# A change to a kernel

A Trainium2 kernel in raw Bass. Each change is traced through the code before it is run; then its result is given, and at the end why.

## The inputs

From the reference program:

~~~python
D_MODEL = 1024
BATCH = 1
SEQ = 512
DEPTH = 2
DEC_BATCH = 8
DEC_SEQ = 1
PAST_LEN = 2048
PAGE_SIZE = 128
N_A = DEPTH // 2
N_B = DEPTH - N_A
MIX_W = D_MODEL
MEM_W = D_MODEL // 4
TOK_W = MIX_W - MEM_W
H_A = 6
DH_A = TOK_W // H_A
H_B = 6
DV_B = TOK_W // H_B
DQK_B = DV_B // 2
H_M = 4
DH_M = MEM_W // H_M
N_MEM = 256
CHUNK = 128
Q_BLOCK = 128
N_GROUPS = 4
EXP_PER_GROUP = 4
N_EXPERTS = N_GROUPS * EXP_PER_GROUP
TOP_K_IN_GROUP = 2
D_EXPERT = D_MODEL // 4
ALPHA = (2.0 * DEPTH) ** 0.25
BETA = (8.0 * DEPTH) ** -0.25
LN_EPS = 1e-5
F32 = jnp.float32
A_SPLITS = (TOK_W, TOK_W, TOK_W, TOK_W, H_A, H_A, MEM_W)
B_SPLITS = (2 * H_B * DQK_B, MEM_W)
KV_SPLITS = (2 * H_B * DQK_B, H_B * DV_B)
A_IN = sum(A_SPLITS)
B_IN = sum(B_SPLITS)
KV_W = sum(KV_SPLITS)
kernel_name = 'yoco_mlstm_diffattn_hmoe_step'
~~~

The reference program's inputs, by name, type and shape:

~~~text
x_prompt: float32 [1, 512, 1024]
x_sample: float32 [8, 1, 1024]
mem_prompt: float32 [1, 256, 1024]
cache_mem_k: float32 [2, 8, 256, 4, 64]
cache_mem_v: float32 [2, 8, 256, 4, 64]
state_mlstm_C: float32 [1, 8, 6, 128, 128]
state_mlstm_n: float32 [1, 8, 6, 128]
state_mlstm_m: float32 [1, 8, 6]
cache_k: float32 [160, 128, 2, 6, 64]
cache_v: float32 [160, 128, 6, 128]
page_table: int32 [8, 16]
w_in_a: float32 [1, 1024, 3340]
b_igate: float32 [1, 6]
b_fgate: float32 [1, 6]
w_in_b: float32 [1, 1024, 1024]
lambda_qk: float32 [1, 4, 64]
subln_g: float32 [1, 128]
w_kv_shared: float32 [1024, 1536]
w_mem_kv: float32 [2, 1024, 512]
w_out: float32 [2, 1024, 1024]
ln_mix_g: float32 [2, 1024]
ln_mix_b: float32 [2, 1024]
ln_ffn_g: float32 [2, 1024]
ln_ffn_b: float32 [2, 1024]
w_group: float32 [2, 1024, 4]
b_group: float32 [2, 4]
w_router: float32 [2, 1024, 16]
b_router: float32 [2, 16]
w_e1: float32 [2, 16, 1024, 256]
w_e3: float32 [2, 16, 1024, 256]
w_e2: float32 [2, 16, 256, 1024]
~~~

## The kernel

This version passes the check below. Parts that the changes do not touch are left out, as marked.

~~~python
from contextlib import ExitStack
import numpy as np
import concourse.bass as bass
import concourse.mybir as mybir
F32 = mybir.dt.float32
I32 = mybir.dt.int32
U32 = mybir.dt.uint32
ALU = mybir.AluOpType
ACT = mybir.ActivationFunctionType
AX = mybir.AxisListType
P = 128
D = 1024
KC = D // P
SEQ = 512
NB = 8
TOK = SEQ + NB
HALF = TOK // 2
PT = SEQ // P
NT = PT + 1
H = 6
HM = 4
DM = 64
NMEM = 256
MT = NMEM // P
TOKW = 768
QSCALE = float(P) ** -0.5
# ... lines 27 to 92 left out
    def link(self, eng, ins):
        self.n += 1
        ins.then_inc(self.sem, 1)
        eng.wait_ge(self.sem, self.n)
def build(nc, I, O, stop=None):
    ctx = ExitStack()
    with ctx:
# ... lines 100 to 109 left out
        XT = sb("XT", [P, KC, TOK])
        CAT = sb("CAT", [P, KC, TOK])
        MEMKT = sb("MEMKT", [P, 2, MT, NMEM])
        MEMV = sb("MEMV", [P, 2, MT, NMEM])
        MQ = sb("MQ", [P, MT, TOK])
# ... lines 115 to 128 left out
        out_done = sem("out_done")
# ... lines 130 to 133 left out
        stores = [0]
        def store(eng, dst, src):
            stores[0] += 1
            eng.dma_start(dst, src).then_inc(out_done, 16)
# ... lines 138 to 140 left out
            for u in units:
                u["n"] = units_done[0]
                units_done[0] += 1
                evac[u["by"]] += 1
                u["emptied"] = evac[u["by"]]
            return units
        def bank_of(u):
            return PB[u["n"] % 4]
        def quarter_outs(width, dsts, funcs):
            return [(lambda b, j=j: b[32 * j:32 * j + NB, 0:width // 4], dsts[j], funcs[j]) for j in range(4)]
        def natural_unit(slab_n, t, outs, by, col=0, width=512, src=XT):
            r = rows(t)
            return dict(slab=slab_n, m=r, w=width, by=by, quarters=t == PT,
                        lhsT=lambda w, k: src[:, k, t * P:t * P + r],
                        rhs=lambda w, k: w[:, k, col:col + width], outs=outs)
        XS = nc.dram_tensor("XS", (ROWS, D), F32, kind="Internal").ap()
        YS = nc.dram_tensor("YS", (ROWS, D), F32, kind="Internal").ap()
        lent = []
        def sem_a(name):
            lent.append(nc.alloc_semaphore(name))
            return lent[-1]
        WHR = 6
        wh_in = [sem_a(f"wh_in{i}") for i in range(WHR)]
        x_in = [sem_a("x_in0"), sem_a("x_in1")]
        wg_in, consts_in, small_in, mem_in, rest_in = (sem_a(n) for n in ("wg_in", "consts_in", "small_in", "mem_in", "rest_in"))
        xs_zero, mk_done, mk_evac = sem_a("xs_zero"), sem_a("mk_done"), sem_a("mk_evac")
# ... lines 167 to 172 stand in the diff
        state_in = [sem_a("state_in0"), sem_a("state_in1")]
        state_out = [sem_a("state_out0"), sem_a("state_out1")]
        vs_out, vb_in, cb_new = sem_a("vs_out"), sem_a("vb_in"), sem_a("cb_new")
        norm_in, prod_ready, qc_ready, sm_out, ns_ready = (sem_a(n) for n in ("norm_in", "prod_ready", "qc_ready", "sm_out", "ns_ready"))
        WH = at("WH", 0, [P, WHR, KC, 256])
        QK = at("QK", 49152, [P, 2 * H, TOK])
        V1 = at("V1", 74112, [P, NT, H, P + 1])
        SO = at("SO", 89600, [P, NT, TOKW])
        MEMT = at("MEMT", 104960, [P, KC, NMEM])
        DEC = at("DEC", 113152, [P, 1280])
        IG = at("IG", 118272, [H, TOK])
        FG = at("FG", 120352, [H, TOK])
        GC = at("GC", 122432, [H, SEQ])
        ROWM = at("ROWM", 124480, [H, SEQ])
        SRC = at("SRC", 126528, [H, SEQ])
        ROWA = at("ROWA", 128576, [H, TOK])
        DG = at("DG", 130656, [H, 3 * H * NB + H])
        COLS = at("COLS", 131264, [P, 2, PT, H])
        WS = at("WS", 131456, [P, PT, H])
        SBC = at("SBC", 131552, [P, 3, H, NB])
        SR = at("SR", 132128, [H, 3, NB])
        SLM = at("SLM", 132224, [H, 2, NB])
        DEN = at("DEN", 132288, [P, 2, PT])
        PR = at("PR", 132320, [P, 2, NB])
        WG = at("WG", 132384, [P, KC, 2 * H])
        SMP = at("SMP", 132768, [P, H, 5, NB])
        MB = at("MB", 133728, [P, SEQ])
        cat_all = CAT[:, :, :].rearrange("p k n -> p (k n)")
        ZERO = cat_all[:, 4 * TOK:4 * TOK + D]
        MKN = cat_all[:, H * TOK:H * TOK + 4 * NMEM].rearrange("p (l t n) -> p l t n", l=2, t=MT)[:, 0]
# ... lines 203 to 205 left out
        CB = xspare[:, 1536:3584].rearrange("p (s b d) -> p s b d", s=2, b=NB)
        VB = xspare[:, 3584:4608].rearrange("p (b d) -> p b d", b=NB)
        SW = xspare[:, 4608:4608 + 8 * H * NB].rearrange("p (s h b) -> p s h b", s=8, h=H)
# ... lines 209 to 243 left out
        def sample_unit(n, dsts, func, bank):
            return [dict(slab=n, m=NB, w=256, by="act", bank=bank, quarters=True,
                         lhsT=lambda w, k: XT[:, k, SEQ:TOK], rhs=lambda w, k: w[:, k, :],
# ... lines 247 to 251 left out
        def mem_units(c, banks):
            dst = (MKN, MEMV[:, 0, :, :])[c]
# ... lines 254 to 275 left out
        for u in order:
            u["prev"] = on_bank.get(u["bank"])
# ... lines 278 to 289 left out
        with nc.Block() as block:
            @block.sync
            def _(sp):
# ... lines 293 to 297 left out
                def state(h):
                    if h >= 2:
                        sp.wait_ge(state_out[h % 2], 16 * (h // 2))
                    sp.dma_start(CB[:, h % 2, :, :], I["C"][:, :, h, :].rearrange("b p d -> p b d")).then_inc(state_in[h % 2], 16)
                def state_back(h):
                    sp.wait_ge(cb_new, h + 1)
                    sp.dma_start(O["C_s"][:, :, h, :].rearrange("b p d -> p b d"), CB[:, h % 2, :, :]).then_inc(state_out[h % 2], 16)
                def maxima(h):
                    sp.dma_start(MB[:, :], MROWS[h:h + 1, :].broadcast_to([P, SEQ])).then_inc(mb_in, 16)
# ... lines 307 to 310 left out
                def values(h):
                    if h > 0:
                        sp.wait_ge(cb_new, h)
                    sp.dma_start(VB[:, :, :].rearrange("p b d -> p (b d)"), VROWS[h:h + 1, :].broadcast_to([P, NB * P])).then_inc(vb_in, 16)
# ... lines 315 to 321 left out
                sp.dma_start(SW[:, 0, :, :], I["nT"]).then_inc(norm_in, 16)
# ... lines 323 to 328 left out
                maxima(0)
                weights(4)
                weights(5)
                values_back(0)
                values(0)
                sp.dma_start(MEMT[:, :, :], I["memT"]).then_inc(mem_in, 16)
                sp.dma_start(WR[:, :, :, :], I["w_r"]).then_inc(rest_in, 16)
                sp.dma_start(PG[:, :], I["pages"]).then_inc(rest_in, 16)
                sp.wait_ge(gates_d, 1)
                store(sp, O["m_p"], ROWA[:, SEQ - 1:SEQ])
                store(sp, O["m_s"], SLM[:, 1, :])
                for h in range(H):
                    if h + 1 < H:
                        sp.wait_ge(e_ready, h + 1)
                        maxima(h + 1)
                    if h > 0:
                        state_back(h - 1)
                        values(h)
                    for n in (WHR + 2 * h, WHR + 2 * h + 1):
                        if n < NWH:
                            weights(n)
                    if 0 < h and h + 1 < H:
                        state(h + 1)
                    if h in (1, 3):
                        values_back((h + 1) // 2)
                sp.wait_ge(ns_ready, H)
# ... lines 355 to 369 stand in the diff
                    for u in units:
                        if u["prev"] is not None:
                            pe.wait_ge(*emptied(u["prev"]))
                        if u.get("gates"):
                            pe.wait_ge(wg_in, 16)
                            for k in range(KC):
                                if k % 4 == 0:
                                    pe.wait_ge(x_in[k // 4], 16)
                                for j in range(4):
                                    last = nc.tensor.matmul(PB[u["bank"]][32 * j:32 * j + H, 0:HALF], WG[:, k, H * (j // 2):H * (j // 2) + H],
                                                            XT[:, k, (j % 2) * HALF:(j % 2 + 1) * HALF], start=(k == 0), stop=(k == KC - 1))
                            last.then_inc(proj_done, 1)
                            continue
                        n = u["slab"]
                        pe.wait_ge(wh_in[n % WHR], 16 * (n // WHR + 1))
                        w = wh(n)
                        for k in range(KC):
                            if u.get("quarters"):
                                for j in range(4):
                                    last = nc.tensor.matmul(PB[u["bank"]][32 * j:32 * j + NB, 0:64], u["lhsT"](w, k), u["rhs"](w, k)[:, j * 64:(j + 1) * 64],
                                                            start=(k == 0), stop=(k == KC - 1))
                                continue
                            last = nc.tensor.matmul(PB[u["bank"]][:, 0:u["w"]], u["lhsT"](w, k), u["rhs"](w, k),
                                                    start=(k == 0), stop=(k == KC - 1))
                        last.then_inc(proj_done, 1)
                def turned_keys():
                    for t in range(MT):
                        pe.wait_ge(*emptied(after_num[5][t]))
                    for a in range(MT):
                        for t in range(MT):
                            last = nc.tensor.transpose(PB[4][:, (a * MT + t) * P:(a * MT + t + 1) * P], MKN[:, t, a * P:(a + 1) * P], ident)
# ... lines 401 to 414 left out
                for h in range(H):
# ... lines 416 to 427 left out
                    else:
                        pe.wait_ge(sm_out, h)
# ... lines 430 to 458 left out
                    for b in range(NB):
                        last = nc.tensor.matmul(SMALLS[:, 4 * NB + b:4 * NB + b + 1], CB[:, h % 2, b, :],
# ... lines 461 to 469 left out
            def _(act):
# ... lines 471 to 500 left out
                for h in range(H):
# ... lines 502 to 509 left out
                    nc.scalar.activation(CN[:, h, :], PB[7][:, 0:P + 1], ACT.Copy, scale=QSCALE).then_inc(cn_out, 1)
# ... lines 511 to 517 left out
                    nc.scalar.activation(CAT[:, h, 0:SEQ], PB[6][:, :], ACT.Copy).then_inc(tokt_out, 1)
# ... lines 519 to 521 left out
            def _(dve):
                def link(ins):
                    dve_chain.link(dve, ins)
                ttt, tsc, stt = nc.vector.tensor_tensor, nc.vector.tensor_scalar, nc.vector.scalar_tensor_tensor
# ... lines 526 to 541 left out
                link(stt(FG[:, :], FG[:, :], 0.0, ROWA[:, :], ALU.min, ALU.subtract))
                link(nc.vector.tensor_tensor_scan(GC[:, :], FG[:, 0:SEQ], SRC[:, :], 0.0, ALU.add, ALU.add))
                link(ttt(SRC[:, :], IG[:, 0:SEQ], GC[:, :], ALU.subtract))
# ... lines 545 to 547 left out
                ttt(ROWA[:, 0:SEQ], GC[:, :], ROWM[:, :], ALU.add).then_inc(gates_c, 1)
                empty(first_v[1:2])
                link(ttt(SLM[:, 0, :], FG[:, SEQ:TOK], SMALL[0:H, 2:2 + NB], ALU.add))
                link(ttt(SLM[:, 1, :], SLM[:, 0, :], IG[:, SEQ:TOK], ALU.max))
                ttt(SR[:, 0, :], SLM[:, 0, :], SLM[:, 1, :], ALU.subtract)
                ttt(SR[:, 1, :], IG[:, SEQ:TOK], SLM[:, 1, :], ALU.subtract).then_inc(gates_c, 1)
# ... lines 554 to 556 left out
                for q in range(3):
                    ttt(DG[:, q * H * NB:(q + 1) * H * NB].rearrange("p (h b) -> p h b", h=H),
                        SR[:, q:q + 1, :].broadcast_to([H, H, NB]),
                        const("ident", 0, H, 0, H).unsqueeze(2).broadcast_to([H, H, NB]), ALU.mult)
# ... lines 561 to 563 left out
                nc.vector.tensor_copy(SBC[:, :, :, :].rearrange("p q h b -> p (q h b)"), PB[7][:, 64:64 + 3 * H * NB])
                link(nc.vector.tensor_copy(COLS[:, :, :, :].rearrange("p q j h -> p (q j h)"), PB[7][:, 0:2 * PT * H]))
                ttt(WS[:, :, :], COLS[:, 0, :, :], PB[7][:, 64 + 3 * H * NB:64 + 3 * H * NB + H].unsqueeze(1).broadcast_to([P, PT, H]),
# ... lines 567 to 569 left out
                prev, new, floor = SBC[:, 0, :, :], SBC[:, 1, :, :], SBC[:, 2, :, :]
                nT, n_new, kd, qk, den, rden, unused, acc = (SW[:, i, :, :] for i in range(8))
# ... lines 572 to 576 left out
                def products(h):
# ... lines 578 to 580 left out
                    q8, k8 = QK[:, h, SEQ:TOK], QK[:, H + h, SEQ:TOK]
                    if h > 0:
                        dve.wait_ge(qc_ready, h)
                    ttt(PR[:, 0, :], q8, k8, ALU.mult)
                    ttt(PR[:, 1, :], q8, nT[:, h, :], ALU.mult).then_inc(prod_ready, 1)
                    stt(kd[:, h, :], k8, QSCALE, new[:, h, :], ALU.mult, ALU.mult)
                    link(ttt(n_new[:, h, :], prev[:, h, :], nT[:, h, :], ALU.mult))
                    ttt(n_new[:, h, :], n_new[:, h, :], kd[:, h, :], ALU.add).then_inc(ns_ready, 1)
                    dve.wait_ge(ns_ready, h + 1)
                def update(h):
                    new_c = CB[:, h % 2, :, :]
                    link(ttt(new_c, new_c, prev[:, h, :].unsqueeze(2).broadcast_to([P, NB, P]), ALU.mult))
                    dve.wait_ge(vb_in, 16 * (h + 1))
                    link(ttt(VB[:, :, :], VB[:, :, :], kd[:, h, :].unsqueeze(2).broadcast_to([P, NB, P]), ALU.mult))
                    ttt(new_c, new_c, VB[:, :, :], ALU.add).then_inc(cb_new, 1)
                exponents(0)
                for h in range(H):
                    dve.wait_ge(exp_done, h + 1)
                    for j in range(PT):
                        last = ttt(decay(j)[:, 0:P], decay(j)[:, 0:P], const("upper"), ALU.mult)
                    link(last)
                    dve.wait_ge(qk_ready, h + 1)
                    for j in range(PT):
                        last = stt(decay(j), qk_bank(j), QSCALE, decay(j), ALU.mult, ALU.mult)
                    last.then_inc(p_ready, 1)
                    products(h)
                    if h > 0:
                        update(h - 1)
                    empty(before_num[h])
                    dve.wait_ge(num_ready, h + 1)
                    nc.vector.tensor_copy(DEN[:, 0, 0:3], PB[4][:, P:P + 2 * (P + 1) + 1:P + 1])
                    link(nc.vector.tensor_copy(DEN[:, 0, 3:4], PB[5][:, P:P + 1]))
                    link(stt(DEN[:, 0, :], DEN[:, 0, :], -1.0, DEN[:, 0, :], ALU.mult, ALU.max))
                    link(ttt(DEN[:, 0, :], DEN[:, 0, :], COLS[:, 1, :, h], ALU.max))
                    link(nc.vector.reciprocal(DEN[:, 1, :], DEN[:, 0, :]))
                    for u in before_num[2 * (h // 2)]:
                        dve.wait_ge(*emptied(u))
                    for i in range(PT):
                        last = stt(SO[:, i, h * P:(h + 1) * P], num_of(i)[:, 0:P], DEN[:, 1, i:i + 1], SO[:, i, h * P:(h + 1) * P],
                                   ALU.mult, ALU.mult)
                    last.then_inc(tok_ready, 1)
                    if h + 1 < H:
                        exponents(h + 1)
# ... lines 624 to 642 stand in the diff
                pool.wait_ge(wh_in[1], 16)
                for g in range(ROWS // P):
                    pool.dma_start(XS[g * P:(g + 1) * P, :], ZERO).then_inc(xs_zero, 16)
                for g in range(NG, ROWS // P):
                    pool.dma_start(YS[g * P:(g + 1) * P, :], ZERO).then_inc(xs_zero, 16)
                pool.wait_ge(xs_zero, 16 * (2 * (ROWS // P) - NG))
        xres_in = sem("xres_in")
        ms_ready, ms_max, ms_exp, ms_norm = sem("ms_ready"), sem("ms_max"), sem("ms_exp"), sem("ms_norm")
        mt_ready, mt_out, mo_ready, mo_out = sem("mt_ready"), sem("mt_out"), sem("mo_ready"), sem("mo_out")
        cm_in, qm_ready = sem("cm_in"), sem("qm_ready")
        ss_ready, ss_max, ss_exp = sem("ss_ready"), sem("ss_max"), sem("ss_exp")
        st2_ready, st2_out, so_ready, so_diag, sf_ready = (
            sem(n) for n in ("st2_ready", "st2_out", "so_ready", "so_diag", "sf_ready"))
        def memory_attention(l):
            with ExitStack() as st:
                PM = sb(f"PM{l}", [P, 2, PT, NMEM], c=st)
                PMT = sb(f"PMT{l}", [P, 2, MT, SEQ], c=st)
                MX = sb(f"MX{l}", [P, 2, 3, PT], c=st)
                QM = sb(f"QM{l}", [P, MT, NB, 32], c=st)
                CMK = sb(f"CMK{l}", [P, NB, MT, NMEM], c=st)
                CMV = sb(f"CMV{l}", [P, NB, MT, NMEM], c=st)
                PSM = sb(f"PSM{l}", [P, 2, NMEM], c=st)
                PST = sb(f"PST{l}", [P, 2, MT * P], c=st)
                OM = sb(f"OM{l}", [P, 2, NMEM], c=st)
                SX = sb(f"SX{l}", [P, 2, 4], c=st)
                b4, b2 = HM * l, 2 * l
                def score_bank(hh, t):
                    return PB[2 * (hh % 2) + t // 2][:, (t % 2) * NMEM:(t % 2 + 1) * NMEM]
                def head_rows(hh):
                    return slice(DM * (hh % 2), DM * (hh % 2) + DM)
# ... lines 673 to 681 stand in the diff
                            sp.dma_start(X[0:NB, PT, :], I["xs"]).then_inc(xres_in, 16)
                    @block.tensor
                    def _(pe):
                        def scores(hh):
                            if hh >= 2:
                                pe.wait_ge(ms_exp, b4 + hh - 1)
                            for t in range(PT):
                                last = nc.tensor.matmul(score_bank(hh, t), MQ[head_rows(hh), hh // 2, t * P:(t + 1) * P],
                                                        MEMKT[head_rows(hh), l, hh // 2, :], start=True, stop=True)
                            last.then_inc(ms_ready, 1)
                        def sample_scores():
                            pe.wait_ge(cm_in, 32 * (l + 1))
                            pe.wait_ge(qm_ready, l + 1)
                            pe.wait_ge(ms_exp, b4 + HM)
                            for g in range(2):
                                for a in range(MT):
                                    for j in range(4):
                                        last = nc.tensor.matmul(PB[2 * g][32 * j:32 * j + 32, 0:NMEM], QM[:, a, 4 * g + j, :],
                                                                CMK[:, 4 * g + j, a, :], start=(a == 0), stop=(a == MT - 1))
                                last.then_inc(ss_ready, 1)
                        scores(0)
                        scores(1)
                        for hh in range(HM):
                            pe.wait_ge(ms_norm, b4 + hh + 1)
                            if hh > 0:
                                pe.wait_ge(mt_out, 2 * (b4 + hh))
# ... lines 708 to 719 left out
                            for m in range(MT):
                                last = nc.tensor.matmul(PB[6 + hh % 2][head_rows(hh), :], MEMV[:, l, m, hh * DM:(hh + 1) * DM],
# ... lines 722 to 730 left out
                            pe.wait_ge(st2_out, b2 + g + 1)
                            for m in range(MT):
                                for j in range(4):
                                    last = nc.tensor.matmul(PB[6 + g][32 * j:32 * j + 32, 0:NMEM],
                                                            PST[:, g, m * P + 32 * j:m * P + 32 * j + 32], CMV[:, 4 * g + j, m, :],
                                                            start=(m == 0), stop=(m == MT - 1))
                            last.then_inc(so_ready, 1)
                        for g in range(2):
                            pe.wait_ge(so_diag, b2 + g + 1)
                            for a in range(MT):
                                last = nc.tensor.matmul(PB[1 + 2 * g][:, a * 4:a * 4 + 4], OM[:, g, a * P:(a + 1) * P],
                                                        const("group_of"), start=True, stop=True)
                            last.then_inc(sf_ready, 1)
                    @block.scalar
                    def _(act):
                        def exponentials(hh):
                            act.wait_ge(ms_max, b4 + hh + 1)
                            for t in range(PT):
                                last = nc.scalar.activation(PM[:, hh % 2, t, :], score_bank(hh, t), ACT.Exp, scale=SSCALE,
                                                            bias=MX[:, hh % 2, 0, t:t + 1], accum_out=MX[:, hh % 2, 1, t:t + 1])
                            last.then_inc(ms_exp, 1)
                        exponentials(0)
                        for hh in range(HM):
                            if hh + 1 < HM:
                                exponentials(hh + 1)
# ... lines 756 to 761 stand in the diff
                            act.wait_ge(ss_max, b2 + g + 1)
                            nc.scalar.activation(PSM[:, g, :], PB[2 * g][:, 0:NMEM], ACT.Exp, scale=SSCALE, bias=SX[:, g, 0:1],
                                                 accum_out=SX[:, g, 1:2]).then_inc(ss_exp, 1)
                    @block.vector
                    def _(dve):
                        def link(ins):
                            dve_chain.link(dve, ins)
                        link(nc.vector.memset(QM[:, :, :, :], 0.0))
# ... lines 770 to 775 stand in the diff
                                dve.wait_ge(ms_norm, b4 + hh - 1)
                            for c in range(2):
                                last = nc.vector.tensor_reduce(MX[:, hh % 2, 2, 2 * c:2 * c + 2],
                                                               PB[2 * (hh % 2) + c][:, :].rearrange("p (t n) -> p t n", t=2),
                                                               AX.X, ALU.max)
                            link(last)
                            nc.vector.tensor_scalar(MX[:, hh % 2, 0, :], MX[:, hh % 2, 2, :], -SSCALE, None, ALU.mult).then_inc(ms_max, 1)
                        maximum(0)
                        maximum(1)
                        for hh in range(HM):
                            dve.wait_ge(ms_exp, b4 + hh + 1)
                            link(nc.vector.reciprocal(MX[:, hh % 2, 2, :], MX[:, hh % 2, 1, :]))
# ... lines 788 to 793 stand in the diff
                                maximum(hh + 2)
                        for g in range(2):
                            dve.wait_ge(ss_ready, b2 + g + 1)
                            link(nc.vector.tensor_reduce(SX[:, g, 2:3], PB[2 * g][:, 0:NMEM], AX.X, ALU.max))
                            nc.vector.tensor_scalar(SX[:, g, 0:1], SX[:, g, 2:3], -SSCALE, None, ALU.mult).then_inc(ss_max, 1)
                        for g in range(2):
                            dve.wait_ge(st2_ready, b2 + g + 1)
                            nc.vector.tensor_copy(PST[:, g, :], PB[4 + g][:, 0:MT * P]).then_inc(st2_out, 1)
                        for g in range(2):
                            link(nc.vector.reciprocal(SX[:, g, 3:4], SX[:, g, 1:2]))
                            dve.wait_ge(so_ready, b2 + g + 1)
                            nc.vector.scalar_tensor_tensor(OM[:, g, :], PB[6 + g][:, 0:NMEM], SX[:, g, 3:4], const("memdiag"),
                                                           ALU.mult, ALU.mult).then_inc(so_diag, 1)
                        for g in range(2):
                            dve.wait_ge(sf_ready, b2 + g + 1)
                            nc.vector.tensor_copy(CAT[:, H:H + MT, SEQ + 4 * g:SEQ + 4 * g + 4],
                                                  PB[1 + 2 * g][:, 0:8].rearrange("p (a b) -> p a b", a=MT))
        half_in = [sem(f"half_in{i}") for i in range(4)]
        wv_in = [sem(f"wv_in{c}") for c in range(3)]
        kv_out = sem("kv_out")
        ln_in, mm_ready, mm_used, var_ready, sd_ready, xn_ready = (
            sem(n) for n in ("ln_in", "mm_ready", "mm_used", "var_ready", "sd_ready", "xn_ready"))
        xt_ready, xt_out, lgt_ready, lgt_out, lg_ready = (
            sem(n) for n in ("xt_ready", "xt_out", "lgt_ready", "lgt_out", "lg_ready"))
        norms = [0]
        def norm_steps(nc, dve, t, n, LNS, GB):
# ... lines 820 to 829 left out
            dve_chain.link(dve, nc.vector.reciprocal(st[:, 15:16], st[:, 14:15]))
# ... lines 831 to 860 left out
        cat_flat = CAT[:, :, :].rearrange("p k n -> p (k n)")
# ... lines 862 to 884 left out
        def output_and_norm(l):
            with ExitStack() as st:
                GB = at(f"GBM{l}", 122880, [P, 2, D])
                LNS = at(f"LNSM{l}", 131072, [P, 2, 20])
                LT = at(f"LT{l}", 131232, [20, TOK])
# ... lines 890 to 894 left out
                with nc.Block() as block:
                    @block.sync
                    def _(sp):
                        for c, name in enumerate(("ln_mix_g", "ln_mix_b")):
                            sp.dma_start(GB[:, c, :], I[name][l:l + 1, :].broadcast_to([P, D])).then_inc(ln_in, 16)
# ... lines 900 to 912 left out
                    def _(pe):
                        pe.wait_ge(wout_in, 32 * (l + 1))
                        for i in range(NT + 1):
                            if i < NT:
# ... lines 917 to 919 left out
                                for c in range(2):
                                    for k in range(KC):
                                        if t < PT:
                                            last = nc.tensor.matmul(PB[2 * (i % 2) + c][:, :], CAT[:, k, t * P:(t + 1) * P],
                                                                    w_out(c)[:, k, :], start=(k == 0), stop=(k == KC - 1))
                                            continue
                                        for j in range(4):
                                            last = nc.tensor.matmul(PB[2 * (i % 2) + c][32 * j:32 * j + NB, 0:P], CAT[:, k, SEQ:TOK],
# ... lines 928 to 954 left out
                    def _(act):
                        for i, t in enumerate(ORDER):
                            deviation_step(nc, act, t, n0 + i, LNS)
                            if i == NT - 1:
                                act.wait_ge(lgt_ready, 2 * l + 1)
                                nc.scalar.activation(LT[:, 0:(PT - 1) * P], PB[2][0:20, 0:(PT - 1) * P], ACT.Copy)
                                nc.scalar.activation(LT[:, SEQ:TOK], PB[2][0:20, 3 * P:3 * P + NB], ACT.Copy).then_inc(lgt_out, 1)
# ... lines 962 to 986 left out
        def route(l, R):
# ... lines 988 to 992 left out
            with nc.Block() as block:
                @block.sync
                def _(sp):
                    if l == 0:
                        sp.wait_ge(mem1_out, 4)
                        sp.dma_start(O["mem_k"][1].rearrange("(t p) d -> p t d", p=P), MKN1).then_inc(mem1_kept, 16)
                        sp.dma_start(O["mem_v"][1].rearrange("(t p) d -> p t d", p=P), MEMV[:, 1, :, :]).then_inc(mem1_kept, 16)
# ... lines 1000 to 1014 left out
                    nc.tensor.matmul(PB[3][:, 0:NT * NE], const("before"), MS[:, 2, :, :].rearrange("p t e -> p (t e)"),
                                     start=True, stop=False)
# ... lines 1017 to 1028 left out
                def _(act):
# ... lines 1030 to 1033 left out
                    if l == 0:
                        for n in range(4):
                            c, t = divmod(n, MT)
                            act.wait_ge(mem1_ready, n + 1)
                            nc.scalar.activation((MKN1, MEMV[:, 1, :, :])[c][:, t, :], PB[(0, 1, 5, 6)[n]][:, 0:256], ACT.Copy).then_inc(mem1_out, 1)
# ... lines 1039 to 1048 left out
                def _(dve):
                    def link(ins):
                        dve_chain.link(dve, ins)
                    tt, ts, stt, red = nc.vector.tensor_tensor, nc.vector.tensor_scalar, nc.vector.scalar_tensor_tensor, nc.vector.tensor_reduce
                    def pick(out, x, m, tmp, first):
# ... lines 1054 to 1056 left out
                        link(tt(fours(tmp), fours(x), m.unsqueeze(2).broadcast_to(shape), ALU.is_equal))
                        link(stt(tmp, tmp, -99.0, const("iota4")[:, 0:4 * m.shape[1]], ALU.mult, ALU.add))
                        link(red(first, fours(tmp), AX.X, ALU.min))
                        link(tt(fours(out), fours(tmp), first.unsqueeze(2).broadcast_to(shape), ALU.is_equal))
# ... lines 1061 to 1073 left out
                    link(stt(by_tile(x4), by_tile(one)[:, :, 4:20], -1e30, LG[:, :, 4:20], ALU.mult, ALU.add))
                    pick(two, x4, low, O4[:, 2, :], M4[:, 1, :])
                    for q, hot in enumerate((by_tile(one)[:, :, 4:20], by_tile(two))):
                        last = tt(MS[:, q, :, :].rearrange("p t (g k) -> p t g k", g=4), hot.rearrange("p t (g k) -> p t g k", g=4),
                                  GHV[:, :, :].unsqueeze(3).broadcast_to([P, NT, 4, 4]), ALU.mult)
# ... lines 1079 to 1090 left out
                    link(stt(KEY[:, 0, :], count[:, FIXED:NE], float(NE), const("iotaov")[:, FIXED:NE], ALU.mult, ALU.subtract))
                    link(tt(SORT[:, 0, :, :], KEY[:, 0, :].unsqueeze(1).broadcast_to(square), KEY[:, 0, :].unsqueeze(2).broadcast_to(square), ALU.is_gt))
                    link(red(KEY[:, 1, :], SORT[:, 0, :, :], AX.X, ALU.add))
                    link(tt(OH[:, :, :], KEY[:, 1, :].unsqueeze(2).broadcast_to(square), const("iotaov")[:, 0:NR].unsqueeze(1).broadcast_to(square), ALU.is_equal))
                    link(tt(SORT[:, :, :, :], OH[:, :, :].unsqueeze(1).broadcast_to([P, 2, NR, NR]),
                            places[:, :, FIXED:NE].unsqueeze(2).broadcast_to([P, 2, NR, NR]), ALU.mult))
# ... lines 1097 to 1101 left out
                    link(tt(past, start.unsqueeze(2).broadcast_to([P, NE, 7]),
                            const("past").unsqueeze(1).broadcast_to([P, NE, 7]), ALU.is_gt))
# ... lines 1104 to 1107 left out
                    link(stt(zero, first_row, -float(ROWS0), cap, ALU.add, ALU.add))
                    link(stt(start, start, float(OVR), zero, ALU.mult, ALU.subtract))
                    every = [P, NT, NE]
                    dve.wait_ge(rk_ready, 2 * l + 2)
                    link(tt(RK[:, 0, :, :], rk, cap.unsqueeze(1).broadcast_to(every), ALU.is_ge))
                    link(tt(RK[:, 0, :, :], RK[:, 0, :, :], start.unsqueeze(1).broadcast_to(every), ALU.mult))
                    link(tt(RK[:, 0, :, :], rk, RK[:, 0, :, :], ALU.add))
                    link(tt(RK[:, 0, :, :], RK[:, 0, :, :], first_row.unsqueeze(1).broadcast_to(every), ALU.add))
# ... lines 1116 to 1120 left out
                    tt(T4[:, 0, :, :], LG[:, :, 0:4], by_tile(top)[:, :, 0:1].broadcast_to([P, NT, 4]), ALU.subtract).then_inc(rt_exp, 1)
# ... lines 1122 to 1124 left out
                    link(tt(SORT[:, 0, :, :], OH[:, :, :].rearrange("p e q -> p q e"), const("iotaov")[:, FIXED:NE].unsqueeze(1).broadcast_to(square), ALU.mult))
# ... lines 1126 to 1129 left out
                    link(tt(of, upto.unsqueeze(1).broadcast_to([P, OVER, NE]), const("iotaov").unsqueeze(2).broadcast_to([P, OVER, NE]), ALU.is_le))
# ... lines 1131 to 1135 left out
                    link(nc.vector.reciprocal(SW2[:, 3, :], SW2[:, 3, :]))
                    dve.wait_ge(rt_done, 2 * l + 2)
                    link(ts(SW2[:, 1, :], SW2[:, 0, :], 1.0, None, ALU.add))
                    link(nc.vector.reciprocal(SW2[:, 1, :], SW2[:, 1, :]))
# ... lines 1140 to 1347 left out
        def combination(l, R):
# ... lines 1349 to 1354 left out
            def on_sp(sp):
                sp.wait_ge(y_all, l + 1)
                for c, name in enumerate(("ln_ffn_g", "ln_ffn_b")):
                    sp.dma_start(GB[:, c, :], I[name][l:l + 1, :].broadcast_to([P, D])).then_inc(ln_in, 16)
# ... lines 1359 to 1399 left out
            def on_dve(dve, first_tile=None):
                stt = nc.vector.scalar_tensor_tensor
                def residual(i):
# ... lines 1403 to 1410 left out
                    dve_chain.link(dve, stt(x, x, ALPHA, y0, ALU.mult, ALU.add))
                    stt(x, y1, WT2[0:r, 1, t:t + 1], x, ALU.mult, ALU.add, accum_out=st[:, 0:1]).then_inc(sum_done, 1)
                    dve.wait_ge(sum_done, NT * l + i + 1)
                    nc.vector.tensor_scalar(st[:, 2:3], st[:, 0:1], -1.0 / D, None, ALU.mult).then_inc(var_ready, 1)
                def normed(i):
# ... lines 1416 to 1419 left out
                    dve_chain.link(dve, nc.vector.reciprocal(st[:, 15:16], st[:, 14:15]))
                    dve_chain.link(dve, stt(x, x, st[:, 2:3], GB[0:r, 0, :], ALU.add, ALU.mult))
                    stt(x, x, st[:, 15:16], GB[0:r, 1, :], ALU.mult, ALU.add).then_inc(xn_ready, 1)
# ... lines 1423 to 1464 left out
        Q12 = at("Q12", 81920, [P, H, TOK])
        K12 = at("K12", 94400, [P, H, TOK])
# ... lines 1467 to 1494 left out
        PP = CAT[:, :, :].rearrange("p k n -> p (k n)")[:, 0:2 * PAST].rearrange("p (g q n) -> p g q n", g=2, q=PAGES)
# ... lines 1496 to 1507 left out
        for c in range(3):
            units.append(dict(slab=c, place=Q_AT[c], m=NB, w=256, by="act", quarters=True,
                              lhsT=lambda w, k: XT[:, k, SEQ:TOK], rhs=lambda w, k: w[:, k, :],
# ... lines 1511 to 1513 left out
        units.append(dict(by="dve", outs=[(lambda b, f=f, q=q: b[DM * q:DM * q + DM, NB * f:NB * f + NB],
                                           QD[DM * q:DM * q + DM, f, :, 2 * f + q], ACT.Copy) for f in range(H) for q in range(2)]))
# ... lines 1516 to 1553 left out
        for hh in range(HM):
# ... lines 1555 to 1570 left out
        before, now, at_stream, at_softmax, last_at = [], 0.0, 0, 0, 0.0
# ... lines 1572 to 1661 left out
        with nc.Block() as block:
# ... lines 1663 to 1711 left out
            def _(pool):
# ... lines 1713 to 1715 left out
                pool.dma_start(O["k12"], K12[:, :, :]).then_inc(kv_out, 16)
                pool.dma_start(O["v"][0:SEQ, :].rearrange("(t p) d -> p t d", p=P), VN[:, 0:PT, :]).then_inc(kv_out, 16)
                pool.dma_start(O["v"][SEQ:TOK, :], VN[0:NB, PT, :]).then_inc(kv_out, 16)
                pool.wait_ge(kv_out, 48)
            @block.tensor
            def _(pe):
# ... lines 1722 to 1922 left out
                for k, (kind, n) in enumerate(items):
# ... lines 1924 to 1974 left out
                    elif kind == "memv":
                        pe.wait_ge(mt_out, 2 * (HM + n + 1))
                        for m in range(MT):
                            last = nc.tensor.matmul(PB[2 * (n % 2)][head_rows(n), :], MEMV[:, 1, m, n * DM:(n + 1) * DM],
# ... lines 1979 to 1982 left out
            def _(act):
# ... lines 1984 to 2049 left out
                for k, (kind, n) in enumerate(items):
# ... lines 2051 to 2077 left out
                    elif kind == "post":
                        act.wait_ge(ot_ready, n + 1)
                        nc.scalar.activation(CAT[:, n, 0:SEQ], post_bank(n)[:, :], ACT.Copy, scale=SMALL[:, 10:11]).then_inc(ot_out, 1)
# ... lines 2081 to 2085 left out
                    elif kind == "memv":
                        act.wait_ge(mo_ready, HM + n + 1)
                        nc.scalar.activation(CAT[head_rows(n), H + n // 2, 0:SEQ], PB[2 * (n % 2)][head_rows(n), :], ACT.Copy).then_inc(mo_out, 1)
                samples(len(items))
            @block.vector
            def _(dve):
                def link(ins):
                    dve_chain.link(dve, ins)
# ... lines 2094 to 2104 left out
                def samples(k):
                    for kind, *a in before[k]:
# ... lines 2107 to 2129 left out
                        elif kind == "cmv":
                            g = a[0]
                            link(nc.vector.reciprocal(SX[:, g, 3:4], SX[:, g, 1:2]))
# ... lines 2133 to 2135 left out
                        elif kind == "cmf":
                            g = a[0]
                            dve.wait_ge(sf_ready, 3 + g)
                            nc.vector.tensor_copy(CAT[:, H:H + MT, SEQ + 4 * g:SEQ + 4 * g + 4],
                                                  PB[6 + g][:, 0:8].rearrange("p (a b) -> p a b", a=MT)).then_inc(cf_done, 1)
                        elif kind == "vown":
# ... lines 2142 to 2144 left out
                            link(nc.vector.reciprocal(SD[:, g, 13:14], SD[:, g, 12:13]))
# ... lines 2146 to 2158 left out
                        elif kind == "sq":
                            nc.vector.tensor_tensor(OS[:, 1, :, :], OS[:, 0, :, :], OS[:, 0, :, :], ALU.mult).then_inc(sq_ready, 1)
                            dve.wait_ge(sq_sd, 1)
                            link(nc.vector.reciprocal(OS[:, 3, :, :], OS[:, 2, :, :]))
                            link(nc.vector.tensor_tensor(OS[:, 0, :, :], OS[:, 0, :, :], OS[:, 3, :, :], ALU.mult))
                            link(nc.vector.tensor_scalar(CAT[:, 0:H, SEQ:TOK], OS[:, 0, :, :], SMALL[:, 10:11], 1.0 - LAM_INIT, ALU.mult, ALU.mult))
# ... lines 2165 to 2182 left out
                def scaled(h):
                    nc.vector.scalar_tensor_tensor(tokens_of(h), tokens_of(h), 1.0 - LAM_INIT,
                                                   SS[:, 2, h, :].unsqueeze(2).broadcast_to([P, PT, P]), ALU.mult, ALU.mult).then_inc(on_ready, 1)
# ... lines 2186 to 2195 left out
                def mem_normalise(hh):
                    dve.wait_ge(ms_exp, HM + hh + 1)
                    link(nc.vector.reciprocal(MX[:, hh % 2, 2, :], MX[:, hh % 2, 1, :]))
# ... lines 2199 to 2218 left out
                for k, (kind, n) in enumerate(items):
                    if kind != "weights":
                        samples(k)
                    if kind == "unit":
                        unit(n)
                        if n == K_ALL - 1:
                            dve.wait_ge(proj_act, act_by(K_ALL))
                            dve.wait_ge(proj_dve, dve_by(K_ALL))
                            nc.vector.tensor_copy(KNEW[:, :, :], K12[:, :, SEQ:TOK]).then_inc(qd_ready, 1)
                        if n == nu - 1:
                            dve.wait_ge(proj_act, act_by(nu))
                            dve.wait_ge(proj_dve, dve_by(nu))
                            for hh in range(HM):
                                last = nc.vector.tensor_copy(QM[head_rows(hh), hh // 2, :, hh], MQ[head_rows(hh), hh // 2, SEQ:TOK])
# ... lines 2233 to 2236 left out
                    elif kind == "weights":
                        h, i = turns[n]
                        dve.wait_ge(de_ready, n + 1)
                        link(nc.vector.reciprocal(MD[:, n % 2, 2, :], MD[:, n % 2, 1, :]))
# ... lines 2241 to 2247 left out
                    elif kind == "values":
                        if n == 17:
                            dve.wait_ge(rms_sd, 1)
                            link(nc.vector.reciprocal(SS[:, 2, 0:POSTS, :], SS[:, 1, 0:POSTS, :]))
                        if n - 17 in range(POSTS):
                            scaled(n - 17)
                        if n == len(turns) - 1:
                            dve.wait_ge(rms_sd, 2)
                            link(nc.vector.reciprocal(SS[:, 2, POSTS:H, :], SS[:, 1, POSTS:H, :]))
# ... lines 2257 to 2274 left out
        with nc.Block() as block:
            @block.sync
            def _(sp):
# ... lines 2278 to 2280 left out
                for i, t in enumerate(ORDER):
                    sp.wait_ge(xn_ready, combine1["first"] + i + 1)
                    store(sp, O["y"][t * P:t * P + rows(t), :], X[0:rows(t), t, :])
                sp.wait_ge(out_done, 16 * stores[0])
# ... lines 2285 to 2301 left out
OUTS = {
    "y": (TOK, D), "k12": (P, H, TOK), "v": (TOK, TOKW),
    "C_s": (NB, P, H, P), "CN_p": (P, H, P + 1), "m_p": (H, 1), "m_s": (H, NB), "n_s": (P, H, NB),
    "mem_k": (2, NMEM, 256), "mem_v": (2, NMEM, 256),
# ... lines 2306 to 2346 left out
def prepare(nc, inputs, stop=None):
    arrays, I, O = {}, {}, {}
    for name, a in lay_out(inputs).items():
        arrays["in_" + name] = a
        I[name] = nc.dram_tensor("in_" + name, a.shape, mybir.dt.from_np(a.dtype), kind="ExternalInput").ap()
    for name, shape in OUTS.items():
        O[name] = nc.dram_tensor("out_" + name, shape, F32, kind="ExternalOutput").ap()
    build(nc, I, O, stop)
    return arrays
def kernel(**inputs):
# ... lines 2357 to 2363 left out
    k = o["k12"].transpose(2, 1, 0).reshape(TOK, 2, H, DM)
    return tuple(np.ascontiguousarray(a) for a in (
        y[:SEQ].reshape(1, SEQ, D), y[SEQ:].reshape(NB, 1, D),
        o["mem_k"].reshape(2, 1, NMEM, HM, DM), o["mem_v"].reshape(2, 1, NMEM, HM, DM),
        o["CN_p"][:, :, :P].transpose(1, 0, 2)[None, None], o["CN_p"][:, :, P].T[None, None], o["m_p"][:, 0][None, None],
        k[:SEQ][None], v[:SEQ].reshape(1, SEQ, H, P),
        o["C_s"].transpose(0, 2, 1, 3)[None], o["n_s"].transpose(2, 1, 0)[None], o["m_s"].T[None],
        k[SEQ:].reshape(NB, 1, 2, H, DM), v[SEQ:].reshape(NB, 1, H, P)))
~~~

## The check

Each version is built for the chip and then run in the instruction-level simulator with its race detector on. The run must end, and the outputs must be finite and agree with the reference within bounds. A version can fail by a data race, a semaphore race, a deadlock, NaN or inf, wrong values, a read of memory that it has not written, or a refusal by the build. The simulator fills memory that was never written with NaN and refuses most reads of bytes that still belong to an earlier tile. The race detector takes semaphore waits and drains, with what follows from them, as order. Queue order serves between TensorE's matmuls and transposes, except in the row-tile case below; on another engine it does not order a compute instruction's write after an earlier compute instruction's read, whatever the distance. It also counts as data races, when nothing orders them, two engines on one PSUM bank and 32-partition quadrant, reads included; two matmuls from different row tiles of one tiling mode into one bank and quadrant; and two Pool instructions in which different Q7 cores both read or both write the same 16 partitions, the cores being counted from each operand's start partition. A wait on an engine's compute instruction covers its earlier compute instructions. Most reads of SBUF or PSUM bytes last written under another tensor's name are refused, padding included.

## Change 1, to the kernel above

~~~diff
--- before.py
+++ after.py
@@ -167,6 +167,7 @@
         gates_a, gates_b, gates_c, gates_d = sem_a("gates_a"), sem_a("gates_b"), sem_a("gates_c"), sem_a("gates_d")
         cols_ready, cols_out, ws_arg, ws_ready = sem_a("cols_ready"), sem_a("cols_out"), sem_a("ws_arg"), sem_a("ws_ready")
         row_out, mb_in, e_ready, exp_done = sem_a("row_out"), sem_a("mb_in"), sem_a("e_ready"), sem_a("exp_done")
+        smp_done, keys_kept = sem_a("smp_done"), sem_a("keys_kept")
         qk_ready, p_ready, num_ready, tok_ready = sem_a("qk_ready"), sem_a("p_ready"), sem_a("num_ready"), sem_a("tok_ready")
         tokt_ready, tokt_out = sem_a("tokt_ready"), sem_a("tokt_out")
         kt_ready, kw_ready, cn_ready, cn_out = sem_a("kt_ready"), sem_a("kw_ready"), sem_a("cn_ready"), sem_a("cn_out")
@@ -355,15 +356,11 @@
                 store(sp, O["n_s"], SW[:, 1, :, :])
                 sp.wait_ge(cn_out, H)
                 store(sp, O["CN_p"], CN[:, :, :])
-                state_back(H - 1)
                 sp.wait_ge(proj_act, evac["act"])
                 sp.wait_ge(proj_dve, evac["dve"])
-                store(sp, O["mem_k"][0].rearrange("(t p) d -> p t d", p=P), MKN)
-                store(sp, O["mem_v"][0].rearrange("(t p) d -> p t d", p=P), MEMV[:, 0, :, :])
+                sp.dma_start(O["mem_k"][0].rearrange("(t p) d -> p t d", p=P), MKN).then_inc(keys_kept, 16)
                 for c in range(2):
                     sp.dma_start(WOUT0[:, c, :, :], I["w_out"][0][:, :, c * 512:(c + 1) * 512]).then_inc(wout_in, 16)
-                sp.wait_ge(out_done, 16 * stores[0])
-                sp.wait_ge(rest_in, 32)
             @block.tensor
             def _(pe):
                 def project(units):
@@ -624,19 +621,6 @@
                     empty(after_num[h])
                     dve.wait_ge(qc_ready, h + 1)
                     nc.vector.tensor_copy(SMP[:, h, :, :].rearrange("p a b -> p (a b)"), SMALLS).then_inc(sm_out, 1)
-                update(H - 1)
-                dve.wait_ge(sm_out, H)
-                link(stt(qk, SMP[:, :, 0, :], QSCALE, new, ALU.mult, ALU.mult))
-                link(ttt(den, SMP[:, :, 1, :], prev, ALU.mult))
-                link(ttt(den, den, qk, ALU.add))
-                link(stt(den, den, -1.0, den, ALU.mult, ALU.max))
-                link(ttt(den, den, floor, ALU.max))
-                link(nc.vector.reciprocal(rden, den))
-                link(ttt(rden, rden, SMP[:, :, 3, :], ALU.mult))
-                link(ttt(qk, qk, SMP[:, :, 2, :], ALU.mult))
-                link(ttt(acc, SMP[:, :, 4, :], prev, ALU.mult))
-                link(ttt(acc, acc, qk, ALU.add))
-                ttt(CAT[:, 0:H, SEQ:TOK], acc, rden, ALU.mult)
             @block.gpsimd
             def _(pool):
                 pool_chain.link(pool, nc.gpsimd.memset(ZERO, 0.0))
@@ -673,9 +657,16 @@
                 with nc.Block() as block:
                     @block.sync
                     def _(sp):
+                        store(sp, O["mem_v"][0].rearrange("(t p) d -> p t d", p=P), MEMV[:, 0, :, :])
                         sp.dma_start(CMK[:, :, :, :], I["cmK"][l]).then_inc(cm_in, 16)
                         sp.dma_start(CMV[:, :, :, :], I["cmV"][l]).then_inc(cm_in, 16)
                         if l == 0:
+                            sp.wait_ge(cb_new, H)
+                            sp.dma_start(O["C_s"][:, :, H - 1, :].rearrange("b p d -> p b d"), CB[:, (H - 1) % 2, :, :]).then_inc(state_out[(H - 1) % 2], 16)
+                            sp.wait_ge(out_done, 16 * stores[0])
+                            sp.wait_ge(keys_kept, 16)
+                            sp.wait_ge(rest_in, 32)
+                            sp.wait_ge(smp_done, 1)
                             sp.wait_ge(state_out[0], 48)
                             sp.wait_ge(state_out[1], 48)
                             sp.dma_start(X[:, 0:PT, :], I["x"].rearrange("(t p) d -> p t d", p=P)).then_inc(xres_in, 16)
@@ -756,6 +747,8 @@
                             act.wait_ge(mt_ready, b4 + hh + 1)
                             nc.scalar.activation(PMT[:, hh % 2, 1, :], PB[5][:, :], ACT.Copy).then_inc(mt_out, 1)
                             act.wait_ge(mo_ready, b4 + hh + 1)
+                            if hh == 0:
+                                act.wait_ge(keys_kept, 16)
                             nc.scalar.activation(CAT[head_rows(hh), H + hh // 2, 0:SEQ], PB[6 + hh % 2][head_rows(hh), :],
                                                  ACT.Copy).then_inc(mo_out, 1)
                         for g in range(2):
@@ -770,6 +763,29 @@
                         for hh in range(HM):
                             last = nc.vector.tensor_copy(QM[head_rows(hh), hh // 2, :, hh], MQ[head_rows(hh), hh // 2, SEQ:TOK])
                         last.then_inc(qm_ready, 1)
+                        ttt, stt = nc.vector.tensor_tensor, nc.vector.scalar_tensor_tensor
+                        prev, new, floor = SBC[:, 0, :, :], SBC[:, 1, :, :], SBC[:, 2, :, :]
+                        n_new, kd, qk, den, rden, unused, acc = (SW[:, i, :, :] for i in range(1, 8))
+                        def last_state():
+                            h = H - 1
+                            new_c = CB[:, h % 2, :, :]
+                            link(ttt(new_c, new_c, prev[:, h, :].unsqueeze(2).broadcast_to([P, NB, P]), ALU.mult))
+                            dve.wait_ge(vb_in, 16 * (h + 1))
+                            link(ttt(VB[:, :, :], VB[:, :, :], kd[:, h, :].unsqueeze(2).broadcast_to([P, NB, P]), ALU.mult))
+                            ttt(new_c, new_c, VB[:, :, :], ALU.add).then_inc(cb_new, 1)
+                        def sample_heads():
+                            dve.wait_ge(sm_out, H)
+                            link(stt(qk, SMP[:, :, 0, :], QSCALE, new, ALU.mult, ALU.mult))
+                            link(ttt(den, SMP[:, :, 1, :], prev, ALU.mult))
+                            link(ttt(den, den, qk, ALU.add))
+                            link(stt(den, den, -1.0, den, ALU.mult, ALU.max))
+                            link(ttt(den, den, floor, ALU.max))
+                            link(nc.vector.reciprocal(rden, den))
+                            link(ttt(rden, rden, SMP[:, :, 3, :], ALU.mult))
+                            link(ttt(qk, qk, SMP[:, :, 2, :], ALU.mult))
+                            link(ttt(acc, SMP[:, :, 4, :], prev, ALU.mult))
+                            link(ttt(acc, acc, qk, ALU.add))
+                            ttt(CAT[:, 0:H, SEQ:TOK], acc, rden, ALU.mult).then_inc(smp_done, 1)
                         def maximum(hh):
                             dve.wait_ge(ms_ready, b4 + hh + 1)
                             if hh >= 2:
@@ -788,6 +804,10 @@
                             for t in range(PT):
                                 last = nc.vector.tensor_scalar(PM[:, hh % 2, t, :], PM[:, hh % 2, t, :], MX[:, hh % 2, 2, t:t + 1], None, ALU.mult)
                             last.then_inc(ms_norm, 1)
+                            if hh == 0:
+                                last_state()
+                            elif hh == 1:
+                                sample_heads()
                             dve.wait_ge(mt_ready, b4 + hh + 1)
                             nc.vector.tensor_copy(PMT[:, hh % 2, 0, :], PB[4][:, :]).then_inc(mt_out, 1)
                             if hh + 2 < HM:
~~~

### Trace

1. The hunks, in order.
 - Two lent semaphores are added, `smp_done` and `keys_kept`.
 - At the sync tail of the mixer block, `state_back(H - 1)` goes, the `mem_k` store becomes a DMA on `keys_kept`, the `mem_v` store goes, and so do the waits on `out_done` and `rest_in`.
 - At the DVE tail of that block, `update(H - 1)` and the sample-head arithmetic go.
 - The memory block's sync gains the `mem_v` store, the last `C_s` DMA and the moved waits.
 - ACT there waits on `keys_kept` at hh 0.
 - DVE there gains the helpers `last_state` and `sample_heads`, called after `ms_norm` of hh 0 and hh 1.

2. Names. The old unpacking was `nT, n_new, kd, qk, den, rden, unused, acc` over `range(8)`. The new one drops `nT` and uses `range(1, 8)`: seven names for seven values, with kd = SW 2, qk = 3, den = 4, rden = 5 and acc = 7, the same slots as before. `ttt`, `stt`, `prev`, `new` and `floor` are defined before the helpers run. The operands are the same SBUF views as in the removed lines, so they are as legal on the Vector engine as before.

3. Does `last_state` read finished bytes?
 - CB slot 5 % 2 = 1 was loaded by `state(5)`. The kept `dve.wait_ge(qc_ready, h + 1)` at h = 5 waits for the PE reads of CB for head 5, so the overwrite of CB follows those reads.
 - The first-block loop still runs `update(h - 1)` for h = 1..5, bringing `cb_new` to 5.
 - `values(5)` on sync waits for `cb_new` 5 and posts the sixth `vb_in`. `dve.wait_ge(vb_in, 16 * (h + 1))` is 96, the exact total.
 - kd for head 5 was written before the `n_new` add that increments `ns_ready`, and DVE waited for `ns_ready` 6.
 Within the helper, the two links order the multiplies before the add. This closes.

4. `cb_new` and `state_out`. The helper's add makes `cb_new` 6, and sync in the memory block waits for `cb_new, H`. The DMA posts to `state_out[1]`. Heads 1, 3 and 5 give 48, and heads 0, 2 and 4 give 48 on the other, so both 48 waits need every increment. Head 5's load waited for `state_out[1]` at 32, so increments of heads 1 and 3 were met earlier. No ambiguous count.

5. Can the new waits form a cycle? Sync first issues the `mem_v` store, CMK and CMV with no wait, then blocks on `cb_new` 6. That needs DVE past `ms_norm` of hh 0, which needs `ms_exp` 1, `ms_max` 1 and `ms_ready` 1; PE supplies the last from `scores(0)` with no sync dependence. `sample_heads` waits only for `sm_out` 6, complete in the earlier block. ACT's `keys_kept` is posted by a DMA issued before this block. At hh 0 and 1 DVE's later `mt_ready` comes from PE after `ms_norm`, which is incremented before the helper. No cycle.

6. MKN against the ACT write. MKN starts at element 6·520 = 3120 of CAT and spans 512 elements, to 3632: exactly CAT[:, 6, 0:512]. hh 0 and hh 1 write CAT[.., 6, 0:SEQ]. The DMA that reads MKN may still be in flight. `if hh == 0: act.wait_ge(keys_kept, 16)` stands before the hh 0 copy and orders hh 1 as well; hh 2 and 3 write row 7. DVE's final CAT[:, 6:8, 512:520] lies outside. One DMA posts the whole 16, which the Trainium skill on DMA says is the value at which all data has landed. Closed.

7. X against the moved accesses. CB, VB and SW sit at xspare 1536..4992. If xspare is X flattened, as the waits suggest, the loads of X overwrite them. Before those loads sync waits for `cb_new` 6 (CB and VB arithmetic done), both `state_out` at 48 (CB read out), `out_done` at all stores (the `n_s` read of SW 1, CN, `m_p`, `m_s`) and `smp_done` 1. The last increment rides on the final `ttt` of `sample_heads`, and covers DVE's earlier instructions. `stores[0]` already includes the new `mem_v` store, which is traced above the wait. Nothing reads or writes SW later in that block.

8. `sample_heads` operands. SMP and SBC are at 132768 and 131552. LT overlaps that area (LT runs 131232..133312), but it is written in `output_and_norm`, a later block. In the memory block the printed tensors come from `sb`, separate from the `at` addresses. The chain den, rden, qk, acc is linked throughout, and the result CAT[:, 0:6, 512:520] meets no other write of the block. ZERO spans 2080..3104 and includes CAT[:, 4, 512:520], but `pool.wait_ge(xs_zero, ...)` is kept in the first block.

9. Does dropping the `cb_new` wait expose the WOUT0 load? Formerly `state_back(H - 1)` held sync until DVE had finished `update(5)`. Now the order before WOUT0 is `ns_ready` H, `cn_out` H, and `proj_act` and `proj_dve` at their totals. WOUT0's address is left out. It takes 2·8·512·4 = 32768 bytes, which would fit in the 49152-byte WH ring; there the readers are projection matmuls, and evacuation totals put all of them in the past. Were it over QK or SO instead, DVE and PE work of head 5 might be exposed. No printed line shows this, so it is not a finding.

10. Other removed waits. `rest_in` 32 is now met by sync in the memory block; no printed line there reads WR or PG. `mem_v` reads MEMV[:, 0], written under `proj_act`/`proj_dve`, and the memory block only reads it. The PSUM banks are not touched by the added DVE lines, so no new bank meeting arises. The lent semaphores were already used in this block (`state_out`), so they still exist there.

11. Weighing. No fault follows from the printed lines. The riskiest new access is ACT's write of CAT[:, 6, 0:512] over MKN while its output DMA may run, closed by the `keys_kept` wait at hh 0; next is the X load over SW, closed by `smp_done`. The remaining uncertainty is the unseen place of WOUT0. The forecast is that the version passes.

Verdict before the run: it passes the check (chance of passing: 84 in 100).

### Result

The version passed the check. It also gave the right result on a Trainium2 chip.

## Why change 1 passed

A near version failed with a semaphore race:

~~~text
SemaphoreRace: Activation (I-2141) waits for semaphore $103 out_done >= 80, which can be met by SP (I-102) (incremented it to 16), SP (I-103) (incremented it to 32), SP (I-167) (incremented it to 48), SP (I-169) (incremented it to 64), SP (I-172) (incremented it to 80) and also by SP (I-103) (incremented it to 32), SP (I-167) (incremented it to 48), SP (I-169) (incremented it to 64), SP (I-172) (incremented it to 80), SP (I-1990) (incremented it to 96): on hardware the wait may pass after either.
~~~

From that version to this one:

~~~diff
--- before.py
+++ after.py
@@ -168,5 +168,5 @@
         cols_ready, cols_out, ws_arg, ws_ready = sem_a("cols_ready"), sem_a("cols_out"), sem_a("ws_arg"), sem_a("ws_ready")
         row_out, mb_in, e_ready, exp_done = sem_a("row_out"), sem_a("mb_in"), sem_a("e_ready"), sem_a("exp_done")
-        smp_done = sem_a("smp_done")
+        smp_done, keys_kept = sem_a("smp_done"), sem_a("keys_kept")
         qk_ready, p_ready, num_ready, tok_ready = sem_a("qk_ready"), sem_a("p_ready"), sem_a("num_ready"), sem_a("tok_ready")
         tokt_ready, tokt_out = sem_a("tokt_ready"), sem_a("tokt_out")
@@ -359,5 +359,5 @@
                 sp.wait_ge(proj_act, evac["act"])
                 sp.wait_ge(proj_dve, evac["dve"])
-                store(sp, O["mem_k"][0].rearrange("(t p) d -> p t d", p=P), MKN)
+                sp.dma_start(O["mem_k"][0].rearrange("(t p) d -> p t d", p=P), MKN).then_inc(keys_kept, 16)
                 for c in range(2):
                     sp.dma_start(WOUT0[:, c, :, :], I["w_out"][0][:, :, c * 512:(c + 1) * 512]).then_inc(wout_in, 16)
@@ -655,5 +655,4 @@
                 def head_rows(hh):
                     return slice(DM * (hh % 2), DM * (hh % 2) + DM)
-                stored_keys = stores[0]
                 with nc.Block() as block:
                     @block.sync
@@ -666,4 +665,5 @@
                             sp.dma_start(O["C_s"][:, :, H - 1, :].rearrange("b p d -> p b d"), CB[:, (H - 1) % 2, :, :]).then_inc(state_out[(H - 1) % 2], 16)
                             sp.wait_ge(out_done, 16 * stores[0])
+                            sp.wait_ge(keys_kept, 16)
                             sp.wait_ge(rest_in, 32)
                             sp.wait_ge(smp_done, 1)
@@ -749,5 +749,5 @@
                             act.wait_ge(mo_ready, b4 + hh + 1)
                             if hh == 0:
-                                act.wait_ge(out_done, 16 * stored_keys)
+                                act.wait_ge(keys_kept, 16)
                             nc.scalar.activation(CAT[head_rows(hh), H + hh // 2, 0:SEQ], PB[6 + hh % 2][head_rows(hh), :],
                                                  ACT.Copy).then_inc(mo_out, 1)
~~~

The easiest place to break is ACT's first write into CAT at hh 0. `MKN` is CAT elements 3120 to 3632, which is exactly `CAT[:, 6, 0:512]`, and its DMA to `mem_k` can still be reading when ACT copies there. The line `act.wait_ge(keys_kept, 16)` orders the write after that read, because one DMA alone increments `keys_kept`.

The near version put `mem_k` on `out_done` through `store` and had ACT wait for `16 * stored_keys`, that is 80: `m_p`, `m_s`, `n_s`, `CN_p` and `mem_k`. The message gives a sixth increment, SP (I-1990), reaching 96. It is likely the `mem_v` store that this version issues in the memory block, which nothing orders after ACT's wait or after the five increments it counts. So 80 could be met without the first of the five, and equally, by the rule, without all of `mem_k`.

The rule comes from the message, and the Trainium skill on DMA agrees: with two DMAs in flight on one semaphore, a later DMA's increments can fill the count. In this version ACT no longer waits on `out_done`. SP waits there for `16 * stores[0]`, again 80, but now that is every store issued so far, so no other increment can stand in.

The trace in hindsight. The forecast was right. Step 6 decided it: `keys_kept` receives 16 from a single DMA, and elements 3120 to 3632 match CAT row 6. Step 7 adds that the `out_done` wait counts the new `mem_v` store, which makes it a total.

One sentence of step 8 is false: the memory block's `sb` tensors cannot all be separate from the `at` addresses. Those tensors take 57472 bytes of a partition, the `at` layout runs to 135776, and `XT`, `CAT`, `MEMKT`, `MEMV` and `MQ` take 45632. That makes 238880, more than the 224 KiB (229376 bytes) which the Trainium skill on SBUF gives a partition. So some of them share bytes with the `at` layout, at a place that is not printed. The pass shows no fault from this for `SMP` or `SBC`, but step 8 had not established it.

Step 9 rested on the unseen address of `WOUT0`, and step 7 on the guess that `xspare` is X flattened. Step 3's use of `qc_ready` rested on its unprinted increment. The pass settles the first doubt for the checker: no race was reported for the `WOUT0` load. It likewise reported none for the X load.

To carry over. When a DMA's completion must guard an overwrite in the middle of a run, check whether its semaphore also counts DMAs issued later and ordered neither after the wait nor after the increments that the wait counts. A wait for part of such a count proves nothing, while a semaphore of its own, or a wait for the total issued, does.
